# A change to a kernel

A Trainium2 kernel in raw Bass. Each change is traced through the code before it is run; then its result is given, and at the end why.

## The inputs

From the reference program:

~~~python
D_MODEL = 1024
BATCH = 1
SEQ = 1024
DEPTH = 1
DEC_BATCH = 8
DEC_SEQ = 1
PAST_LEN = 8192
PAGE_SIZE = 128
EPS = 1e-6
D_S5 = D_MODEL // 2
S5_GROUP_CH = 16
S5_GROUPS = D_S5 // S5_GROUP_CH
S5_STATE = 64
D_LRU = D_MODEL // 2
LRU_HEADS = 8
LRU_BW = D_LRU // LRU_HEADS
CONV_W = 4
LRU_C = 8.0
PEER_HEADS = 8
PEER_DQ = 256
PEER_DK = PEER_DQ // 2
N_KEYS = 128
N_EXPERTS = N_KEYS * N_KEYS
PEER_TOPK = 16
PEER_BLOCK = 128
D_IN = D_S5 + 2 * D_LRU + 2 * D_MODEL
SPLITS = (D_S5, D_S5 + D_LRU, D_S5 + 2 * D_LRU, D_S5 + 2 * D_LRU + D_MODEL)
kernel_name = "hybrid_s5_rglru_peer_step"
~~~

The reference program's inputs, by name, type and shape:

~~~text
x_prompt: float32 [1, 1024, 1024]
x_sample: float32 [8, 1, 1024]
state_s5_re: float32 [1, 8, 32, 64]
state_s5_im: float32 [1, 8, 32, 64]
state_lru_h: float32 [1, 8, 512]
state_conv: float32 [1, 8, 3, 512]
w_in: float32 [1, 1024, 3584]
s5_lam_re: float32 [1, 32, 64]
s5_lam_im: float32 [1, 32, 64]
s5_log_dt: float32 [1, 32]
s5_b_re: float32 [1, 32, 64, 16]
s5_b_im: float32 [1, 32, 64, 16]
s5_c_re: float32 [1, 32, 16, 64]
s5_c_im: float32 [1, 32, 16, 64]
s5_d: float32 [1, 512]
s5_w_glu: float32 [1, 512, 512]
s5_b_glu: float32 [1, 512]
conv_w: float32 [1, 4, 512]
conv_b: float32 [1, 512]
lru_w_a: float32 [1, 8, 64, 64]
lru_b_a: float32 [1, 8, 64]
lru_w_x: float32 [1, 8, 64, 64]
lru_b_x: float32 [1, 8, 64]
lru_lam: float32 [1, 8, 64]
w_proj_a: float32 [1, 512, 1024]
w_proj_b: float32 [1, 512, 1024]
w_out: float32 [1, 1024, 1024]
norm_mix: float32 [1, 1024]
norm_ffn: float32 [1, 1024]
peer_w_q: float32 [1, 1024, 2048]
peer_keys: float32 [1, 8, 2, 128, 128]
peer_u: float32 [1, 16384, 1024]
peer_v: float32 [1, 16384, 1024]
norm_final: float32 [1024]
~~~

## The kernel

This version passes the check below. Parts that the changes do not touch are left out, as marked.

~~~python
from contextlib import ExitStack
import numpy as np
import concourse.bass as bass
from concourse import mybir
F32 = mybir.dt.float32
U32 = mybir.dt.uint32
I32 = mybir.dt.int32
ALU = mybir.AluOpType
ACT = mybir.ActivationFunctionType
AX = mybir.AxisListType.X
P = 128
D = 1024
KT = D // P
SEQ = 1024
NS = 8
TOK = SEQ + NS
TILES = SEQ // P
# ... lines 18 to 24 stand in the diff
SJ = 16
CONV = 4
HEADS = 8
TOPK = 16
NKEY = 128
# ... lines 30 to 35 stand in the diff
BH = TOPK // PAIR
# ... lines 37 to 39 left out
UV = 8
PE4, DVE4 = 3, 1
SB_AT = 104
SA = PAIR * (SB_AT + 1)
# ... lines 44 to 63 stand in the diff
    return AT_PROJ + 6 * h + 4
def at_q(h):
    return AT_Q + 6 * h
# ... lines 67 to 84 left out
def need(engine, semaphore, value):
    if not isinstance(value, int) or value > 0:
        engine.wait_ge(semaphore, value)
def interleaved(steps, done):
    def upto(t):
        while done[0] < t:
            next(steps)
            done[0] += 1
# ... lines 93 to 99 left out
class Arena:
    def __init__(self, tensor, at=0):
        self.tensor, self.at = tensor, at
    def take(self, *dims, dt=F32):
        n = int(np.prod(dims))
        v = self.tensor[:, self.at:self.at + n]
        self.at += n
        if dt != F32:
            v = v.bitcast(dt)
        if len(dims) == 2:
            v = v.rearrange("p (a b) -> p a b", a=dims[0])
        elif len(dims) == 3:
            v = v.rearrange("p (a b c) -> p a b c", a=dims[0], b=dims[1])
        return v
def build(nc, i_, o_):
    with ExitStack() as ctx:
        ARENA = 53100
        arena = ctx.enter_context(nc.sbuf_tensor("arena", [P, ARENA], F32))
        psum = ctx.enter_context(nc.psum_tensor("psum", [P, 8, 512], F32))
# ... lines 119 to 122 left out
        def sem(name):
            return ctx.enter_context(nc.semaphore(name))
        T = Arena(arena)
        cosT = T.take(SJ, SEG)
        sinT = T.take(SJ, SEG)
        s5_at = T.at
# ... lines 129 to 138 stand in the diff
        nffn = ga.rearrange("p a b -> p (a b)")[:, 0:D]
        us_at = T.at
        uS = T.take(QT, N)
        xl = T.take(QT, N + CONV - 1)
        xc = T.take(QT, N)
        gy = T.take(QT, N)
        lru_at = T.at
        rT = T.take(QT, N)
        yS = T.take(QT, N)
# ... lines 148 to 161 left out
        ident = T.take(P)
        ones = T.take(P)
# ... lines 164 to 175 stand in the diff
        slru = T.take(QT, NS)
        dum = T.take(NS)
        convb, dskip, bglu = prm[:, 0:4], prm[:, 4:8], prm[:, 8:12]
        bgate, lam, sp4 = prm[:, 12:20], prm[:, 20:24], prm[:, 24:28]
        convw = prm[:, 28:40]
        convw3 = T.take(QT)
        ztmp = T.take(QT, 6)
        S = Arena(arena, s5_at)
        lre, lim, ldt, th = (S.take(SJ) for _ in range(4))
# ... lines 185 to 206 stand in the diff
        acc = [R.take(D) for _ in range(2)]
        dg = R.take(2 * PAIR, P)
# ... lines 209 to 215 left out
        g8 = R.take(TOPK)
        iS = R.take(HEADS, dt=U32)
# ... lines 218 to 233 stand in the diff
        si = K.take(4, 16, dt=U32)
        pos = K.take(2, 16, dt=U32)
# ... lines 236 to 240 left out
        const_ok = sem("const_ok")
        cz = sem("cz")
        halo_ok = sem("halo_ok")
        set_a = sem("set_a")
# ... lines 245 to 250 stand in the diff
        slot_in = [sem(f"slot_in{k}") for k in range(RING)]
# ... lines 252 to 255 left out
        unit = sem("unit")
        evac = sem("evac")
        conv_ok = sem("conv_ok")
        tanh_ok = sem("tanh_ok")
        lru_ok = sem("lru_ok")
        bu_ok = sem("bu_ok")
# ... lines 262 to 270 stand in the diff
        sq2_ok, ms2_ok, rt2_ok = sem("sq2_ok"), sem("ms2_ok"), sem("rt2_ok")
# ... lines 272 to 287 left out
        second_ok = sem("second_ok")
# ... lines 289 to 299 left out
        PB = [psum[:, 0, :], psum[:, 1, :]]
        SB = [psum[:, 2, :], psum[:, 3, :]]
        YB = [psum[:, 4, :], psum[:, 5, :]]
        OUTB = [PB, YB, SB]
        MIXB = [SB, YB]
        PV = psum[:, 6:8, :]
        PVf = PV.rearrange("p a b -> p (a b)")
        PS = psum[:, 4:6, :]
        PSf = PS.rearrange("p a b -> p (a b)")
        x2_at = [acc[0], x_tok[:, 0], x_tok[:, 1]]
# ... lines 310 to 315 stand in the diff
        @block.sync
        def _(sp):
# ... lines 318 to 321 left out
            def load_weights(l):
# ... lines 323 to 329 stand in the diff
            for l in range(RING):
                load_weights(l)
            sp.dma_start(bd, i_["lru_bd"]).then_inc(bd_in, 16)
            def wait(semaphore, value):
                sp.wait_ge(semaphore, value)
                sp.sem_inc(sp_at, 1)
            def load_x(c, last):
                wait(lru_ok, QT * (c + 1))
# ... lines 338 to 399 left out
        def _(pool):
            pool.memset(ident, 0.0).then_inc(cz, 1)
            pool.memset(ones, 1.0).then_inc(const_ok, 1)
            pool.memset(xl[:, :, 0:CONV - 1], 0.0).then_inc(halo_ok, 1)
# ... lines 404 to 410 stand in the diff
            def gather(r, column):
                pool.indirect_dma_start(uvring[:, r], None, i_["uv"],
                                        bass.IndirectOffsetOnAxis(column, 0)).then_inc(uv_in[r], 16)
            def gathers(c, first, last):
                for i in range(first, last):
                    if i < SLOT // 2 and i % TOPK == 0:
                        pool.wait_ge(idx_ok, HEADS * c + i // TOPK + 1)
                        pool.sem_inc(pool_at, 1)
# ... lines 419 to 444 left out
        def _(act):
            def af(out, in_, f, **kw):
                return nc.scalar.activation(out, in_, f, **kw)
# ... lines 448 to 494 left out
            def sample():
                act.wait_ge(sc_in, 32)
                for h in range(0, HEADS, PAIR):
# ... lines 498 to 503 left out
                    for k in range(PAIR):
                        af(w8[:, h + k], mk2, ACT.Copy, scale=wS[:, h + k:h + k + 1]).then_inc(w8_ok, 1)
            def sample_squares():
                act.wait_ge(adds_ok, 1)
                af(PSf[0:NS], x_tok[0:NS, 1], ACT.Square, accum_out=ss[0:NS, 0:1]).then_inc(sums_ok, 1)
# ... lines 509 to 514 stand in the diff
                    ins = af(en[0:rows, t], esh[0:rows, t], ACT.Exp, accum_out=esum[0:rows, t:t + 1])
# ... lines 516 to 531 stand in the diff
                    af(gy[:, q, 0:n], PB[q % 2][:, 0:n], ACT.Gelu_apprx_tanh).then_inc(evac, 1)
                for q in range(QT):
                    upto(at_gate(q))
                    for s, dst in ((0, rT), (1, iT)):
# ... lines 536 to 543 stand in the diff
                            af(rT[:, q, 0:n], rT[:, q, 0:n], ACT.Tanh, scale=sp4[:, q:q + 1])
                    elif m == 1:
                        act.drain()
                        af(sT[:, :, 0:n], rT[:, :, 0:n], ACT.Sqrt).then_inc(tanh_ok, 1)
# ... lines 548 to 560 stand in the diff
                    af(rT[:, q, 0:n], PB[q % 2][:, 0:n], ACT.Sigmoid, bias=bglu[:, q:q + 1]).then_inc(evac, 1)
                upto(AT_X2)
# ... lines 563 to 567 left out
                act.sem_inc(sq2_ok, 1)
# ... lines 569 to 583 left out
                for h in range(HEADS):
# ... lines 585 to 605 left out
                    if last:
                        act.dma_start(s8_dram[:, h, :], flat(sS8[0:NS])).then_inc(s8_out, 16)
# ... lines 608 to 610 left out
                if last:
                    act.wait_ge(s8_out, 16 * HEADS)
                    act.dma_start(flat(sS[0:NS * HEADS, 0:2]), s8_dram.rearrange("t h k -> (t h) k")).then_inc(s8_in, 16)
                    soft(HEADS * CH, NS * HEADS, 1)
# ... lines 615 to 627 stand in the diff
            chunk(CH - 1, CH - 2, True)
            for s, _ in enumerate(batches(CH - 1, OWN, BC + 5, None), OWN):
# ... lines 630 to 636 left out
        def _(dve):
            V = nc.vector
            def tt(out, a, b, op):
                return V.tensor_tensor(out, a, b, op)
            def ts(out, a, s1, s2=None, op0=ALU.mult, op1=ALU.add):
                if s2 is None:
                    return V.tensor_scalar(out, a, s1, None, op0)
                return V.tensor_scalar(out, a, s1, s2, op0, op1)
            def stt(out, a, s1, b, op0=ALU.mult, op1=ALU.add):
                return V.scalar_tensor_tensor(out=out, in0=a, scalar=s1, in1=b, op0=op0, op1=op1)
# ... lines 647 to 650 left out
            def norm_mean(c, n):
                dve.wait_ge(ss_ok, c + 1)
                ts(rstd[:, 0:n], SB[0][:, 0:n], 1.0 / D, EPS).then_inc(ms_ok, 1)
            def norm_scale(c, n):
# ... lines 655 to 657 left out
                for k in range(KT):
# ... lines 659 to 669 stand in the diff
            dve.drain()
            tt(mk2, mk2, mk, ALU.mult)
            dve.drain()
            dve.sem_inc(v_dve, 2 * DVE4)
# ... lines 674 to 742 left out
            chain(
                lambda: tt(zl[4], zl[4], zl[2], ALU.mult),
                lambda: ts(zl[4], zl[4], 2.0),
# ... lines 746 to 755 stand in the diff
                lambda: V.reciprocal(den, den),
                lambda: ts(e5, a_re, 1.0, None, ALU.subtract),
# ... lines 758 to 760 left out
                lambda: tt(fre, e3, den, ALU.mult),
                lambda: tt(e3, a_im, lre, ALU.mult),
# ... lines 763 to 801 stand in the diff
                                                    (sinT, (0, 1), (1, 0), ALU.add)):
                    tt(b4[0], small(p0, 0), small(p1, 1), ALU.mult)
                    tt(b4[1], small(p2, 0), small(p3, 1), ALU.mult)
# ... lines 805 to 815 stand in the diff
                ts(xc[:, q, 0:C], xl[:, q, 0:C], convw[:, q:q + 1], convb[:, q:q + 1])
# ... lines 817 to 821 left out
                if last:
# ... lines 823 to 866 stand in the diff
                n = N if last else C
                if q == 0:
                    dve.wait_ge(tanh_ok, c + 1)
                r, s, i, h = rT[:, q, 0:n], sT[:, q, 0:n], iT[:, q, 0:n], sT[:, q, 0:n]
                ts(r, r, 1.0, None, ALU.add)
                tt(i, i, xc[:, q, 0:n], ALU.mult)
                dve.drain()
                V.reciprocal(r, r)
                dve.drain()
                tt(s, s, r, ALU.mult)
                dve.drain()
                ts(r, r, 2.0, -1.0)
                stt(i, i, 2.0, s, ALU.mult, ALU.mult)
                dve.drain()
                V.tensor_tensor_scan(h[:, 0:C], r[:, 0:C], i[:, 0:C], lcar[:, q:q + 1], ALU.mult, ALU.add)
                if last:
                    tt(dum, r[:, C:N], slru[:, q], ALU.mult)
                    dve.drain()
                    tt(h[:, C:N], dum, i[:, C:N], ALU.add)
                dve.drain()
                V.tensor_copy(lcar[:, q:q + 1], h[:, C - 1:C])
                if last:
                    V.tensor_copy(slru[:, q], h[:, C:N])
# ... lines 890 to 900 stand in the diff
                SV, SI, IA = sv[0:rows, 0:K2], si[0:rows, 0:K2], iab[0:rows, 0:K2]
                X1, X2, CT, PO = cd[0:rows, 0:tiles], cd2[0:rows, 0:tiles], ct[0:rows, 0:tiles], pos[0:rows, 0:tiles]
# ... lines 903 to 1015 left out
            def sample_mean():
                dve.wait_ge(sums_ok, 1)
                ts(ss[0:NS, 0:1], ss[0:NS, 0:1], 1.0 / D, EPS).then_inc(fms_ok, 1)
            def sample_scale():
# ... lines 1020 to 1023 left out
                stt(x_tok[0:NS, 1], x_tok[0:NS, 1], ss[0:NS, 1:2], nfs[0:NS], ALU.mult, ALU.mult).then_inc(yos_ok, 1)
# ... lines 1025 to 1055 stand in the diff
                    tt(uS[:, q, 0:n], yS[:, q, 0:n], rT[:, q, 0:n], ALU.mult).then_inc(a_ok, 1)
                for m in range(KT):
# ... lines 1058 to 1063 left out
                    tt(hT[:, m, 0:n], A, B2, ALU.add).then_inc(mix_ok, 1)
# ... lines 1065 to 1083 left out
                for t, rn, r0 in rows_of(last):
                    stt(hn_at[t][0:rn], x2_at[t][0:rn], ss[0:rn, t:t + 1], nffn[0:rn], ALU.mult, ALU.mult).then_inc(hn_ok, 1)
                for h in range(HEADS):
                    upto(at_q(h))
                    dve.wait_ge(s_ev, HEADS * c + h + 1)
                    dve.sem_inc(dve_at, 1)
                    for third, _ in enumerate(topk(HEADS * c + h, P, 2, lambda t, h=h: gn[:, HEADS * t + h],
                                                   lambda t, h=h: idxn[:, HEADS * t + h])):
                        if third < 2:
                            upto(at_q(h) + 2 * third + 2)
                        if h == 1 and not last:
                            if third == 1:
                                norm_mean(c + 1, columns(c + 1))
                            elif third == 2:
                                norm_scale(c + 1, columns(c + 1))
                    dve.sem_inc(idx_ok, 1)
                upto(BC)
                if last:
                    dve.wait_ge(s8_in, 16)
                    for _ in topk(HEADS * CH, NS * HEADS, 1, lambda t: g8[0:NS * HEADS], lambda t: i8[0:NS * HEADS]):
                        pass
                    dve.sem_inc(i8_ok, 1)
# ... lines 1106 to 1119 left out
        def _(pe):
            mm = nc.tensor.matmul
            def norm_sum(c, n):
                pe.wait_ge(sq_ok, c + 1)
                for k in range(KT):
                    ins = mm(SB[0][:, 0:n], ones, ga[:, k, 0:n], start=(k == 0), stop=(k == KT - 1))
# ... lines 1126 to 1129 left out
            def project(c, u, l, rhs, k, n):
# ... lines 1131 to 1134 left out
                for t in range(k):
# ... lines 1136 to 1157 stand in the diff
                pe.wait_ge(dg_ok, BC * c + b + 1)
                for k in range(PAIR):
                    i = PAIR * b + k
                    if not on_dve(i):
                        j = i % (SLOT // 2)
                        for half in range(2):
                            at = D + 512 * half
                            ins = mm(PV[:, half], dg[:, PAIR * (b % 2) + k], uvring[:, i % UV, at:at + 512],
# ... lines 1166 to 1174 left out
            def sample():
                for h in range(HEADS):
                    pe.wait_ge(w8_ok, h + 1)
                    for half in range(2):
                        at = D + 512 * half
                        ins = mm(PS[0:NS, half], w8[:, h], uvring[:, (SA + h) % UV, at:at + 512],
                                 start=(h == 0), stop=(h == HEADS - 1))
                    ins.then_inc(vs_pe, 1)
            def chunk(c, cp, last):
# ... lines 1184 to 1189 left out
                for u in range(U_GATE, U_GA):
                    q, s = divmod(u - U_GATE, 2)
                    if s == 0:
                        upto(at_gate(q))
# ... lines 1194 to 1233 stand in the diff
                    upto(at_mix(m))
# ... lines 1235 to 1241 stand in the diff
                    for side, src in ((1, gy), (0, uS)):
                        for t in range(QT):
                            ins = mm(MIXB[m % 2][side][:, 0:n], w[:, 512 * side + P * t:512 * side + P * t + P],
                                     src[:, t, 0:n], start=(t == 0), stop=(t == QT - 1))
                    ins.then_inc(unit, 1)
                for k in range(KT):
# ... lines 1248 to 1252 left out
                    for t, rn, r0 in rows_of(last):
                        for half in range(2):
                            ins = mm(OUTB[t][half][0:rn], hT[:, k, r0:r0 + rn], w[:, 512 * half:512 * half + 512],
# ... lines 1256 to 1268 left out
                for h in range(HEADS):
# ... lines 1270 to 1275 left out
                    pe.wait_ge(evac, EVACS * c + 40 + 2 * h + 2)
# ... lines 1277 to 1279 left out
                    for t, rn, r0 in rows_of(last):
                        for s in range(2):
                            dst = SB[h % 2][0:rn, NKEY * s:NKEY * s + NKEY] if t == 2 else \
                                YB[h % 2][:, NKEY * (2 * t + s):NKEY * (2 * t + s) + NKEY]
# ... lines 1284 to 1298 stand in the diff
            chunk(0, None, False)
# ... lines 1300 to 1323 left out
    c_raw = np.zeros((P, 2, SJ, 32), np.float32)
    c_all = [states(a[n][0].transpose(0, 2, 1)) for n in ("s5_c_re", "s5_c_im")]
    for g2 in range(2):
# ... lines 1327 to 1335 left out
    ins = {
        "xT": chans(x), "x_tok": x, "w_in": w_in[order], "w_glu": tiles(a["s5_w_glu"][0]),
        "w_ab": np.concatenate([tiles(a["w_proj_a"][0]), tiles(a["w_proj_b"][0])], axis=2),
        "w_out": a["w_out"][0].reshape(KT, P, D),
        "lam_re": states(a["s5_lam_re"][0]), "lam_im": states(a["s5_lam_im"][0]),
        "log_dt": a["s5_log_dt"][0].reshape(SJ, 2).T,
# ... lines 1342 to 1352 left out
    ins = {f"in_{k}": np.ascontiguousarray(v) for k, v in ins.items()}
# ... lines 1354 to 1370 left out
~~~

## The check

Each version is built for the chip and then run in the instruction-level simulator with its race detector on. The run must end, and the outputs must be finite and agree with the reference within bounds. A version can fail by a data race, a semaphore race, a deadlock, NaN or inf, wrong values, a read of memory that it has not written, or a refusal by the build. The simulator fills memory that was never written with NaN and refuses most reads of bytes that still belong to an earlier tile. The race detector takes semaphore waits and drains, with what follows from them, as order. Queue order serves between TensorE's matmuls and transposes, except in the row-tile case below; on another engine it does not order a compute instruction's write after an earlier compute instruction's read, whatever the distance. It also counts as data races, when nothing orders them, two engines on one PSUM bank and 32-partition quadrant, reads included; two matmuls from different row tiles of one tiling mode into one bank and quadrant; and two Pool instructions in which different Q7 cores both read or both write the same 16 partitions, the cores being counted from each operand's start partition. A wait on an engine's compute instruction covers its earlier compute instructions. Most reads of SBUF or PSUM bytes last written under another tensor's name are refused, padding included.

## Change 1, to the kernel above

~~~diff
--- before.py
+++ after.py
@@ -18,7 +18,7 @@
 C = 256
 CH = SEQ // C
 N = C + NS
-SEG = 128
+SEG = 64
 EPS = 1e-6
 DB = 512
 QT = DB // P
@@ -30,6 +30,7 @@
 RING = 4
 SLOTS = 28 + 4 + 8 + 8 + 16
 NEG = -3.0e38
+CONSTS = 10
 PAIR = 2
 BT = HEADS * TOPK // PAIR
 BC = 2 * BT
@@ -44,20 +45,24 @@
 U_XL, U_U, U_YL, U_GATE, U_GA, U_GB, U_GLU, U_MIX, U_OUT, U_Q, UNITS = 0, 4, 8, 12, 20, 28, 36, 40, 48, 56, 72
 EVACS = 56
 AT_GATE, AT_S5, AT_LRU, AT_Y, AT_GLU, AT_MIX, AT_OUT, AT_X2, AT_TR, AT_PROJ, AT_Q = \
-    12, 14, 46, 51, 52, 55, 64, 72, 75, 76, 82
+    14, 17, 23, 25, 50, 53, 62, 71, 74, 75, 81
 SECOND_AT = 10
 def at_in(u):
-    return u
-def at_s5(j):
-    return AT_S5 + 2 * j
+    return 5 * u // 4
+def at_ga(m):
+    return 16 + 2 * m
+def at_s5(jp):
+    return AT_S5 + 4 * jp
+def at_y(q):
+    return AT_Y + 8 * q
 def at_gate(q):
     return AT_GATE + q // 2
 def at_lru(q):
-    return AT_LRU + 3 * q // 2
+    return AT_LRU + 8 * q
 def at_mix(m):
     return AT_MIX + m
 def at_out(k):
-    return AT_OUT + k
+    return AT_OUT + 9 * k // 8
 def at_proj(h, s):
     return AT_PROJ + 6 * h + 2 * s
 def at_scores(h):
@@ -129,10 +134,12 @@
         rc = T.take(2, C)
         rs = T.take(2, C)
         rv = T.take(2, C)
-        hb = T.take(3, 2, C)
+        hb = [T.take(2, 2, 2 * SEG + 1) for _ in range(2)]
         s5_end = T.at
-        bT = T.take(2, QT, P)
-        cT = T.take(2, SJ, 32)
+        wT = T.take(4 * QT, P)
+        cT = T.take(4, SJ, 32)
+        kT = T.take(2 * QT, P)
+        s0 = T.take(2, SJ, NS)
         hT = T.take(KT, N)
         ga = T.take(KT, N)
         gb = T.take(KT, N)
@@ -164,12 +171,13 @@
         bd = T.take(QT, 2, P)
         nmix = T.take(KT)
         prm = T.take(40)
-        mag = T.take(SJ)
+        mag, mag2 = T.take(SJ), T.take(SJ)
+        a_re, a_im = T.take(SJ), T.take(SJ)
         pre = T.take(2, SJ, NS)
         hS = T.take(2, SJ, NS)
         carr = T.take(2, SJ)
-        mid = T.take(2)
-        midt = T.take(2)
+        mid = T.take(2, 2)
+        midt = [T.take(2, 2) for _ in range(2)]
         lcar = T.take(QT)
         cSmp = T.take(QT, NS)
         sconv = T.take(QT, CONV - 1, NS)
@@ -185,22 +193,24 @@
         e0, e1, e2, e3, e4, e5 = (S.take(SJ) for _ in range(6))
         fre, fim = S.take(SJ), S.take(SJ)
         ei = S.take(SJ, dt=I32)
-        TA, TB = SEG // 16, 16
-        NT = TA + TB
+        TA, TB = SEG // 8, 8
+        NT = TA + TB + 1
         tau = S.take(NT)
         angles = S.take(2, SJ, NT)
         q0, q1 = angles[:, 0], angles[:, 1]
         q2 = S.take(SJ, NT)
         sc = S.take(2, SJ, NT)
         assert S.at <= s5_end
-        W = Arena(arena, lru_at)
+        W = Arena(arena, T.at)
         braw = W.take(2, SJ, 16)
-        bp = W.take(2, SJ, 32)
+        craw = W.take(2, SJ, 32)
+        bp = [W.take(2, SJ, 32) for _ in range(2)]
         b0, b1 = W.take(SJ, 16), W.take(SJ, 16)
-        s0 = W.take(2, SJ, NS)
-        HJ = SJ // 4
+        c0, c1 = W.take(SJ, 32), W.take(SJ, 32)
+        gre, gim, a2re, a2im = (W.take(SJ) for _ in range(4))
+        HJ = SJ // 2
         big, big2 = W.take(HJ, SEG), W.take(HJ, SEG)
-        assert W.at <= lru_at + 4 * QT * N
+        assert W.at <= T.at + UV * 2 * D
         R = Arena(arena, T.at)
         uvring = R.take(UV, 2 * D)
         hn = [R.take(D) for _ in range(2)]
@@ -218,16 +228,15 @@
         gS, accS, acS, wS = (R.take(HEADS) for _ in range(4))
         mk, mk2 = R.take(NS), R.take(NS)
         w8 = R.take(HEADS, NS)
-        sS = R.take(4, NKEY)
+        sS = xc.rearrange("p a b -> p (a b)")[:, 0:4 * NKEY].rearrange("p (a b) -> p a b", a=4)
         nfs = hT.rearrange("p a b -> p (a b)")[:, 0:D]
         ss = R.take(3)
         iota = R.take(16)
         assert R.at <= ARENA, R.at
         K = Arena(arena, s5_at)
         sM = K.take(4, NKEY)
-        cd = K.take(2, 256)
-        cd2 = K.take(2, 256)
         oh = K.take(4, 256)
+        cd, cd2 = oh[:, 0:2], oh[:, 2:4]
         sv = K.take(4, 16)
         ct, esh, en = K.take(2, 16), K.take(2, 16), K.take(2, 16)
         esum, ersum = K.take(2), K.take(2)
@@ -245,6 +254,7 @@
         set_b = sem("set_b")
         bp_ok = sem("bp_ok")
         bt_mm = sem("bt_mm")
+        wt_ok, kt_ok, s5_ok = sem("wt_ok"), sem("kt_ok"), sem("s5_ok")
         x_in = sem("x_in")
         tok_in = sem("tok_in")
         nf_in = sem("nf_in")
@@ -262,9 +272,8 @@
         bu_read = sem("bu_read")
         h_ok = sem("h_ok")
         y_mm = sem("y_mm")
-        y_ok = sem("y_ok")
         z_ok = sem("z_ok")
-        smp_mm, smp_ok = sem("smp_mm"), sem("smp_ok")
+        smp_mm = sem("smp_mm")
         a_ok = sem("a_ok")
         mix_ok = sem("mix_ok")
         x2_ok = sem("x2_ok")
@@ -310,6 +319,10 @@
         hn_at = [hn[0], hn1, hns]
         def flat(v):
             return v.rearrange("p a b -> p (a b)")
+        def halves(v):
+            return v.rearrange("p (r n) -> p r n", r=2)
+        def parities(v):
+            return v.rearrange("p (n r) -> p r n", r=2)
         def rows_of(last):
             return [(0, P, 0), (1, P, P)] + ([(2, NS, C)] if last else [])
         block = ctx.enter_context(nc.Block())
@@ -323,7 +336,7 @@
                 width = weights[l].shape[1]
                 sp.dma_start(ring[:, l % RING, 0:width], weights[l]).then_inc(slot_in[l % RING], 16)
             for name, dst in (("lam_re", lre), ("lam_im", lim), ("prm", prm), ("nmix", nmix), ("b_raw", braw),
-                              ("c_raw", cT), ("s5_0", s0), ("sconv", sconv), ("slru", slru), ("convw3", convw3)):
+                              ("c_raw", craw), ("s5_0", s0), ("sconv", sconv), ("slru", slru), ("convw3", convw3)):
                 sp.dma_start(dst, i_[name]).then_inc(par_in, 16)
             for g2 in range(2):
                 sp.dma_start(ldt[64 * g2:64 * g2 + 64, :], i_["log_dt"][g2].partition_broadcast(64)).then_inc(par_in, 16)
@@ -404,7 +417,11 @@
             pool.wait_ge(cz, 1)
             pool.affine_select(out=ident, in_=ident, compare_op=ALU.not_equal, fill=1.0, base=0,
                                pattern=[[-1, P]], channel_multiplier=1).then_inc(const_ok, 1)
-            for out, pattern, base, mult in ((tau[:, 0:TA], [[TB, TA]], 0, 0), (tau[:, TA:NT], [[1, TB]], 1, 0),
+            pool.memset(bp[0], 0.0).then_inc(const_ok, 1)
+            pool.memset(bp[1], 0.0).then_inc(const_ok, 1)
+            pool.memset(kT, 0.0).then_inc(const_ok, 1)
+            for out, pattern, base, mult in ((tau[:, 0:TA], [[2 * TB, TA]], 0, 0), (tau[:, TA:TA + TB], [[2, TB]], 2, 0),
+                                             (tau[:, TA + TB:NT], [[1, 1]], 1, 0),
                                              (iota, [[1, 16]], 0, 0), (mk, [[-16, NS]], 0, 1)):
                 pool.iota(out, pattern, base=base, channel_multiplier=mult,
                           allow_small_or_imprecise_dtypes=True).then_inc(const_ok, 1)
@@ -509,6 +526,15 @@
             def sample_root():
                 act.wait_ge(fms_ok, 1)
                 af(ss[0:NS, 1:2], ss[0:NS, 0:1], ACT.Sqrt).then_inc(frs_ok, 1)
+            def z(c, q, last, upto):
+                upto(at_y(q))
+                act.wait_ge(y_mm, SJ // 2 * c + 2 * q + 2)
+                if q == 0:
+                    need(act, second_ok, c)
+                ins = af(parities(yS[:, q, 0:C]), halves(YB[q % 2][:, 0:C]), ACT.Gelu_apprx_tanh)
+                if last:
+                    ins = af(yS[:, q, C:N], YB[q % 2][:, C:N], ACT.Gelu_apprx_tanh)
+                ins.then_inc(z_ok, 1)
             def soft(n, rows, tiles):
                 act.wait_ge(cs_ok, n + 1)
                 for t in range(tiles):
@@ -516,16 +542,28 @@
                 ins.then_inc(exp_ok, 1)
             def chunk(c, cp, last):
                 n = N if last else C
+                first = cp is None
                 upto = paced(batches, c, cp)
                 act.wait_ge(halo_ok, c + 1)
                 for q in range(QT):
                     upto(at_in(U_XL + q))
                     act.wait_ge(unit, UNITS * c + U_XL + q + 1)
                     af(xl[:, q, CONV - 1:CONV - 1 + n], PB[q % 2][:, 0:n], ACT.Copy).then_inc(evac, 1)
+                    if first and q == 1:
+                        act.wait_ge(set_a, 1)
+                        af(e1, e0, ACT.Tanh)
+                        af(ztmp[:, :, 1], ztmp[:, :, 0], ACT.Exp)
+                    if first and q == 3:
+                        act.drain()
+                        act.wait_ge(set_a, 2)
+                        af(sc, angles, ACT.Sin).then_inc(set_b, 1)
                 for q in range(QT):
                     upto(at_in(U_U + q))
                     act.wait_ge(unit, UNITS * c + U_U + q + 1)
-                    af(uS[:, q, 0:n], PB[q % 2][:, 0:n], ACT.Copy).then_inc(evac, 1)
+                    ins = af(halves(uS[:, q, 0:C]), parities(PB[q % 2][:, 0:C]), ACT.Copy)
+                    if last:
+                        ins = af(uS[:, q, C:N], PB[q % 2][:, C:N], ACT.Copy)
+                    ins.then_inc(evac, 1)
                 for q in range(QT):
                     upto(at_in(U_YL + q))
                     act.wait_ge(unit, UNITS * c + U_YL + q + 1)
@@ -536,8 +574,21 @@
                         act.wait_ge(unit, UNITS * c + U_GATE + 2 * q + s + 1)
                         af(dst[:, q, 0:n], PB[s][:, 0:n], ACT.Sigmoid,
                            bias=bgate[:, 4 * s + q:4 * s + q + 1]).then_inc(evac, 1)
+                if first:
+                    act.wait_ge(bt_mm, 1)
+                    for k, bank in enumerate(SB + YB):
+                        ins = af(flat(wT[:, QT * k:QT * k + QT]), bank, ACT.Copy)
+                    ins.then_inc(wt_ok, 1)
+                    act.wait_ge(bt_mm, 2)
+                    for k in range(4):
+                        r = slice(32 * k, 32 * k + 32)
+                        for d in range(2):
+                            ins = af(kT[r, QT * d:QT * d + QT, r], PV[r, d, 0:P].rearrange("p (q b) -> p q b", b=32), ACT.Copy)
+                    ins.then_inc(kt_ok, 1)
                 for m in range(2 * KT):
-                    upto(at_s5(m))
+                    if m >= 5 and m % 4 == 1:
+                        z(c, (m - 5) // 4, last, upto)
+                    upto(at_ga(m))
                     if m == 0:
                         act.drain()
                         for q in range(QT):
@@ -548,13 +599,7 @@
                     act.wait_ge(unit, UNITS * c + U_GA + m + 1)
                     dst = (ga if m < KT else gb)[:, m % KT, 0:n]
                     af(dst, PB[m % 2][:, 0:n], ACT.Sigmoid).then_inc(evac, 1)
-                for q in range(QT):
-                    upto(AT_Y)
-                    act.wait_ge(y_ok, QT * c + q + 1)
-                    af(yS[:, q, 0:C], yS[:, q, 0:C], ACT.Gelu_apprx_tanh).then_inc(z_ok, 1)
-                if last:
-                    act.wait_ge(smp_ok, 2)
-                    af(yS[:, :, C:N], yS[:, :, C:N], ACT.Gelu_apprx_tanh).then_inc(z_ok, 1)
+                z(c, QT - 1, last, upto)
                 upto(AT_GLU)
                 for q in range(QT):
                     act.wait_ge(unit, UNITS * c + U_GLU + q + 1)
@@ -615,13 +660,7 @@
             act.sem_inc(sum_ok, 1)
             norm_squares(0, C)
             norm_root(0, C)
-            act.wait_ge(set_a, 1)
-            af(e1, e0, ACT.Tanh)
-            af(ztmp[:, :, 1], ztmp[:, :, 0], ACT.Exp)
-            act.drain()
-            act.wait_ge(set_a, 2)
-            af(sc, angles, ACT.Sin).then_inc(set_b, 1)
-            act.wait_ge(const_ok, 6)
+            act.wait_ge(const_ok, CONSTS)
             chunk(0, None, False)
             with act.Fori(0, CH - 2) as cp:
                 chunk(cp + 1, cp, False)
@@ -659,11 +698,10 @@
                     stt(hT[:, k, 0:n], hT[:, k, 0:n], nmix[:, k:k + 1], rstd[:, 0:n], ALU.mult, ALU.mult).then_inc(hT_ok, 1)
             dve.memset(carr, 0.0)
             dve.memset(lcar, 0.0)
-            dve.memset(bp, 0.0)
             dve.wait_ge(par_in, 16 * 12)
             norm_mean(0, C)
             norm_scale(0, C)
-            dve.wait_ge(const_ok, 6)
+            dve.wait_ge(const_ok, CONSTS)
             ts(mk2, mk, 0.0, None, ALU.is_ge)
             dve.drain()
             ts(mk, mk, 16.0, None, ALU.is_lt)
@@ -746,10 +784,11 @@
                 lambda: tt(zl[4], zl[4], zl[5], ALU.add),
                 lambda: ts(sp4, zl[4], 4.0),
             )
-            a_re, a_im, den = e0, e1, e2
+            den = e2
             chain(
-                lambda: tt(a_re, mag, sc[:, 1, :, TA], ALU.mult),
-                lambda: tt(a_im, mag, sc[:, 0, :, TA], ALU.mult),
+                lambda: tt(a_re, mag, sc[:, 1, :, TA + TB], ALU.mult),
+                lambda: tt(a_im, mag, sc[:, 0, :, TA + TB], ALU.mult),
+                lambda: tt(mag2, mag, mag, ALU.mult),
                 lambda: tt(e3, lre, lre, ALU.mult),
                 lambda: tt(e4, lim, lim, ALU.mult),
                 lambda: tt(den, e3, e4, ALU.add),
@@ -763,39 +802,32 @@
                 lambda: tt(e4, e5, lim, ALU.mult),
                 lambda: tt(e3, e3, e4, ALU.subtract),
                 lambda: tt(fim, e3, den, ALU.mult),
+                lambda: tt(e3, a_re, fre, ALU.mult),
+                lambda: tt(e4, a_im, fim, ALU.mult),
+                lambda: tt(gre, e3, e4, ALU.subtract),
+                lambda: tt(e3, a_re, fim, ALU.mult),
+                lambda: tt(e4, a_im, fre, ALU.mult),
+                lambda: tt(gim, e3, e4, ALU.add),
+                lambda: tt(a2re, mag2, sc[:, 1, :, TA], ALU.mult),
+                lambda: tt(a2im, mag2, sc[:, 0, :, TA], ALU.mult),
             )
             def over(a, n):
                 return a.unsqueeze(2).to_broadcast([P, SJ, n])
-            for part, (x, y, op) in enumerate(((0, 1, ALU.subtract), (1, 0, ALU.add))):
-                tt(b0, over(fre, 16), braw[:, x], ALU.mult)
-                tt(b1, over(fim, 16), braw[:, y], ALU.mult)
-                dve.drain()
-                for g2 in range(2):
-                    r = slice(64 * g2, 64 * g2 + 64)
-                    tt(bp[r, part, :, 16 * g2:16 * g2 + 16], b0[r], b1[r], op)
-                dve.drain()
-            ts(cT[:, 1], cT[:, 1], -1.0)
-            dve.drain()
+            ts(craw[:, 1], craw[:, 1], -1.0)
+            for dst, fr, fi in ((bp[0], gre, gim), (bp[1], fre, fim)):
+                for part, (x, y, op) in enumerate(((0, 1, ALU.subtract), (1, 0, ALU.add))):
+                    tt(b0, over(fr, 16), braw[:, x], ALU.mult)
+                    tt(b1, over(fi, 16), braw[:, y], ALU.mult)
+                    dve.drain()
+                    for g2 in range(2):
+                        r = slice(64 * g2, 64 * g2 + 64)
+                        tt(dst[r, part, :, 16 * g2:16 * g2 + 16], b0[r], b1[r], op)
+                    dve.drain()
             dve.sem_inc(bp_ok, 1)
-            for part, (x, y, op) in enumerate(((0, 1, ALU.subtract), (1, 0, ALU.add))):
-                w0, w1 = b0[:, :, 0:NS], b1[:, :, 0:NS]
-                tt(w0, over(a_re, NS), s0[:, x], ALU.mult)
-                tt(w1, over(a_im, NS), s0[:, y], ALU.mult)
-                dve.drain()
-                tt(pre[:, part], w0, w1, op)
-                dve.drain()
-            for q in range(QT):
-                for k in range(CONV - 1):
-                    if k == 0:
-                        ts(cSmp[:, q], sconv[:, q, 0], convw[:, q:q + 1], convb[:, q:q + 1])
-                    else:
-                        V.scalar_tensor_tensor(out=cSmp[:, q], in0=sconv[:, q, k], scalar=convw[:, 4 * k + q:4 * k + q + 1],
-                                               in1=cSmp[:, q], op0=ALU.mult, op1=ALU.add)
-                    dve.drain()
-            for quarter in range(SJ // HJ):
-                js = slice(HJ * quarter, HJ * quarter + HJ)
+            for half in range(SJ // HJ):
+                js = slice(HJ * half, HJ * half + HJ)
                 def small(part, axis, js=js):
-                    v = sc[:, part, js, 0:TA] if axis == 0 else sc[:, part, js, TA:NT]
+                    v = sc[:, part, js, 0:TA] if axis == 0 else sc[:, part, js, TA:TA + TB]
                     return v.unsqueeze(3 if axis == 0 else 2).to_broadcast([P, HJ, TA, TB])
                 b4 = [x.rearrange("p j (a b) -> p j a b", a=TA) for x in (big, big2)]
                 for dst, (p0, p1), (p2, p3), op in ((cosT, (1, 1), (0, 0), ALU.subtract),
@@ -805,11 +837,34 @@
                     dve.drain()
                     tt(dst[:, js], big, big2, op)
                     dve.drain()
-            dve.wait_ge(bt_mm, 1)
-            for part in range(2):
-                V.tensor_copy(flat(bT[:, part]), SB[part])
-            dve.drain()
-            dve.sem_inc(bp_ok, 1)
+            def c_tables():
+                for r, (ar, ai) in enumerate(((a_re, a_im), (a2re, a2im))):
+                    for part, (x, y, op) in enumerate(((0, 1, ALU.add), (1, 0, ALU.subtract))):
+                        tt(c0, over(ar, 32), craw[:, x], ALU.mult)
+                        tt(c1, over(ai, 32), craw[:, y], ALU.mult)
+                        dve.drain()
+                        tt(cT[:, 2 * r + part], c0, c1, op)
+                        dve.drain()
+                dve.wait_ge(kt_ok, 1)
+                for q in range(QT):
+                    stt(kT[:, q], ident, dskip[:, q:q + 1], kT[:, q])
+                dve.drain()
+                dve.sem_inc(s5_ok, 1)
+            def sample_states():
+                w0, w1 = [flat(v)[:, 0:SJ * NS].rearrange("p (a b) -> p a b", b=NS) for v in (rc, rs)]
+                for part, (x, y, op) in enumerate(((0, 1, ALU.subtract), (1, 0, ALU.add))):
+                    tt(w0, over(a_re, NS), s0[:, x], ALU.mult)
+                    tt(w1, over(a_im, NS), s0[:, y], ALU.mult)
+                    dve.drain()
+                    tt(pre[:, part], w0, w1, op)
+                    dve.drain()
+                for q in range(QT):
+                    for k in range(CONV - 1):
+                        if k == 0:
+                            ts(cSmp[:, q], sconv[:, q, 0], convw[:, q:q + 1], convb[:, q:q + 1])
+                        else:
+                            stt(cSmp[:, q], sconv[:, q, k], convw[:, 4 * k + q:4 * k + q + 1], cSmp[:, q])
+                        dve.drain()
             def conv(c, q, last):
                 n = N if last else C
                 dve.wait_ge(evac, EVACS * c + U_XL + q + 1)
@@ -823,44 +878,51 @@
                     stt(xc[:, q, C:N], xl[:, q, 3 + C:3 + N], convw3[:, q:q + 1], cSmp[:, q])
                     dve.drain()
                 dve.sem_inc(conv_ok, 1)
-            def by_seg(v):
-                return v.rearrange("p a (s t) -> p (a s) t", t=SEG)
-            def s5(c, j):
-                bu = SB[j % 2].rearrange("p (a t) -> p a t", t=SEG)
-                h = hb[:, j % 3]
-                cos4 = cosT[:, j].unsqueeze(1).to_broadcast([P, 4, SEG])
-                sin4 = sinT[:, j].unsqueeze(1).to_broadcast([P, 4, SEG])
-                cosE, sinE = cosT[:, j, SEG - 1:SEG], sinT[:, j, SEG - 1:SEG]
-                m = mag[:, j:j + 1].to_broadcast([P, SEG])
-                dve.wait_ge(bu_ok, SJ * c + j + 1)
-                tt(by_seg(rc), bu, cos4, ALU.mult)
-                tt(by_seg(rs), bu, sin4, ALU.mult).then_inc(bu_read, 1)
-                dve.drain()
-                tt(rv[:, 0], rc[:, 0], rs[:, 1], ALU.add)
-                tt(rv[:, 1], rc[:, 1], rs[:, 0], ALU.subtract)
-                dve.drain()
+            def s5(c, jp):
+                js = slice(2 * jp, 2 * jp + 2)
+                bu = psum[:, 2:4, 0:C].rearrange("p j (a t) -> p j a t", t=SEG)
+                h = hb[jp % 2]
+                by4 = [v.rearrange("p j (a t) -> p j a t", t=SEG) for v in (rc, rs, rv)]
+                by2 = [v.rearrange("p j (a s t) -> p j a s t", a=2, s=2) for v in (rc, rs, rv)]
+                cos4, sin4 = [v[:, js].unsqueeze(2).to_broadcast([P, 2, 4, SEG]) for v in (cosT, sinT)]
+                cosE, sinE = [v[:, js, SEG - 1].unsqueeze(2).to_broadcast([P, 2, 2]) for v in (cosT, sinT)]
+                rc2, rs2, rv2 = [[v[:, :, 2 * SEG * k:2 * SEG * k + 2 * SEG] for k in range(2)] for v in (rc, rs, rv)]
+                dve.wait_ge(bu_ok, SJ // 2 * c + jp + 1)
+                tt(by4[0], bu, cos4, ALU.mult)
+                tt(by4[1], bu, sin4, ALU.mult).then_inc(bu_read, 1)
+                dve.drain()
+                tt(rv2[0], rc2[0], rs2[1], ALU.add)
+                tt(rv2[1], rc2[1], rs2[0], ALU.subtract)
+                dve.drain()
+                def scan(k, part, jj, start):
+                    j = 2 * jp + jj
+                    v = by2[2][:, jj, part, k]
+                    V.tensor_tensor_scan(v, mag2[:, j:j + 1].to_broadcast([P, SEG]), v, start, ALU.mult, ALU.add)
                 for part in range(2):
-                    V.tensor_tensor_scan(rv[:, part, 0:SEG], m, rv[:, part, 0:SEG], carr[:, part, j:j + 1], ALU.mult, ALU.add)
-                dve.drain()
-                g = [rv[:, part, SEG - 1:SEG] for part in range(2)]
-                ts(midt[:, 0:1], g[1], sinE)
-                ts(midt[:, 1:2], g[0], sinE)
-                dve.drain()
-                stt(mid[:, 0:1], g[0], cosE, midt[:, 0:1], ALU.mult, ALU.subtract)
-                stt(mid[:, 1:2], g[1], cosE, midt[:, 1:2], ALU.mult, ALU.add)
+                    for jj in range(2):
+                        scan(0, part, jj, carr[:, part, 2 * jp + jj:2 * jp + jj + 1])
+                dve.drain()
+                end = by2[2][:, :, :, 0, SEG - 1]
+                tt(midt[0], end, cosE, ALU.mult)
+                tt(midt[1], end, sinE, ALU.mult)
+                dve.drain()
+                tt(mid[:, :, 0], midt[0][:, :, 0], midt[1][:, :, 1], ALU.subtract)
+                tt(mid[:, :, 1], midt[0][:, :, 1], midt[1][:, :, 0], ALU.add)
                 dve.drain()
                 for part in range(2):
-                    V.tensor_tensor_scan(rv[:, part, SEG:C], m, rv[:, part, SEG:C], mid[:, part:part + 1], ALU.mult, ALU.add)
-                dve.drain()
-                tt(by_seg(rc), by_seg(rv), cos4, ALU.mult)
-                tt(by_seg(rs), by_seg(rv), sin4, ALU.mult)
-                dve.drain()
-                if j >= 3:
-                    dve.wait_ge(y_mm, SJ * c + j - 2)
-                tt(h[:, 0], rc[:, 0], rs[:, 1], ALU.subtract)
-                tt(h[:, 1], rc[:, 1], rs[:, 0], ALU.add)
-                dve.drain()
-                V.tensor_copy(carr[:, :, j:j + 1], h[:, :, C - 1:C])
+                    for jj in range(2):
+                        scan(1, part, jj, mid[:, jj, part:part + 1])
+                dve.drain()
+                tt(by4[0], by4[2], cos4, ALU.mult)
+                tt(by4[1], by4[2], sin4, ALU.mult)
+                if jp >= 2:
+                    dve.wait_ge(y_mm, SJ // 2 * c + jp - 1)
+                V.tensor_copy(h[:, :, :, 0], carr[:, :, js])
+                dve.drain()
+                tt(h[:, 0, :, 1:2 * SEG + 1], rc2[0], rs2[1], ALU.subtract)
+                tt(h[:, 1, :, 1:2 * SEG + 1], rc2[1], rs2[0], ALU.add)
+                dve.drain()
+                V.tensor_copy(carr[:, :, js], h[:, :, :, 2 * SEG])
                 dve.drain()
                 dve.sem_inc(h_ok, 1)
             def lru(c, q, last):
@@ -890,11 +952,6 @@
                 tt(gy[:, q, 0:n], gy[:, q, 0:n], h, ALU.mult)
                 dve.drain()
                 dve.sem_inc(lru_ok, 1)
-            def y_tile(c, q):
-                if q == 0:
-                    need(dve, second_ok, c)
-                dve.wait_ge(y_mm, SJ * c + 4 * q + 4)
-                stt(yS[:, q, 0:C], uS[:, q, 0:C], dskip[:, q:q + 1], YB[q % 2][:, 0:C]).then_inc(y_ok, 1)
             def topk(n, rows, tiles, weights, experts):
                 K2 = 2 * tiles
                 src, M, O = sS[0:rows, 0:K2], sM[0:rows, 0:K2], oh[0:rows, 0:K2]
@@ -1025,31 +1082,25 @@
             def chunk(c, cp, last):
                 n = N if last else C
                 upto = paced(batches, c, cp)
+                if last:
+                    sample_states()
                 for q in range(QT):
                     upto(at_in(U_XL + q) + 1)
                     conv(c, q, last)
                 if not last:
                     V.tensor_copy(xl[:, :, 0:3], xl[:, :, C:C + 3]).then_inc(halo_ok, 1)
-                for j in range(SJ):
-                    upto(at_s5(j))
-                    s5(c, j)
-                    if j >= 6 and j % 4 == 2:
-                        y_tile(c, (j - 6) // 4)
-                for q in range(QT):
-                    upto(at_lru(q))
-                    lru(c, q, last)
-                    if last and q == QT - 1:
-                        dve.wait_ge(smp_mm, 4)
-                        tt(hS.rearrange("p a b c -> p (a b c)"), pre.rearrange("p a b c -> p (a b c)"), SB[0][:, 0:2 * SJ * NS],
-                           ALU.add).then_inc(smp_ok, 1)
-                upto(AT_Y)
-                y_tile(c, QT - 1)
+                if cp is None:
+                    c_tables()
+                for jp in range(SJ // 2):
+                    upto(at_s5(jp))
+                    s5(c, jp)
+                    if jp % 2 == 1:
+                        upto(at_lru(jp // 2))
+                        lru(c, jp // 2, last)
                 if last:
-                    dve.wait_ge(smp_mm, 5)
-                    for q in range(QT):
-                        stt(yS[:, q, C:N], uS[:, q, C:N], dskip[:, q:q + 1], SB[1][:, NS * q:NS * q + NS])
-                    dve.drain()
-                    dve.sem_inc(smp_ok, 1)
+                    dve.wait_ge(smp_mm, 4)
+                    tt(hS.rearrange("p a b c -> p (a b c)"), pre.rearrange("p a b c -> p (a b c)"), SB[0][:, 0:2 * SJ * NS],
+                       ALU.add)
                 upto(AT_GLU + 2)
                 for q in range(QT):
                     dve.wait_ge(evac, EVACS * c + U_GLU + q + 1)
@@ -1136,22 +1187,49 @@
                     ins = mm(PB[u % 2][:, 0:n], w[:, P * t:P * t + P], rhs[:, t, 0:n], start=(t == 0), stop=(t == k - 1))
                 ins.then_inc(unit, 1)
             def s5_in(c, j):
-                o = 32 * (j % 4)
-                if j >= 2:
-                    pe.wait_ge(bu_read, SJ * c + j - 1)
-                pe.wait_ge(evac, EVACS * c + U_U + j // 4 + 1)
+                o, q, jp = 32 * (j % 4), j // 4, j // 2
+                if j % 2 == 0 and jp >= 1:
+                    pe.wait_ge(bu_read, SJ // 2 * c + jp)
+                pe.wait_ge(evac, EVACS * c + U_U + q + 1)
                 for part in range(2):
-                    ins = mm(SB[j % 2][:, C * part:C * part + C], bT[o:o + 32, part, j // 4], uS[o:o + 32, j // 4, 0:C],
-                             start=True, stop=True)
-                ins.then_inc(bu_ok, 1)
-            def s5_out(c, j):
-                o, q = 32 * (j % 4), j // 4
-                pe.wait_ge(h_ok, SJ * c + j + 1)
-                if j % 4 == 0 and q >= 2:
-                    pe.wait_ge(y_ok, QT * c + q - 1)
-                for part in range(2):
-                    ins = mm(YB[q % 2][o:o + 32, 0:C], cT[:, part, j], hb[:, j % 3, part], start=(part == 0), stop=(part == 1))
+                    for r in range(2):
+                        ins = mm(SB[j % 2][:, 2 * SEG * part:2 * SEG * part + 2 * SEG], wT[o:o + 32, QT * (2 * r + part) + q],
+                                 uS[o:o + 32, q, 2 * SEG * r:2 * SEG * r + 2 * SEG], start=(r == 0), stop=(r == 1))
+                if j % 2 == 1:
+                    ins.then_inc(bu_ok, 1)
+            def s5_out(c, jp, n):
+                q = jp // 2
+                if jp % 2 == 0:
+                    if q >= 2:
+                        pe.wait_ge(z_ok, QT * c + q - 1)
+                    mm(YB[q % 2][:, 0:n], kT[:, q], uS[:, q, 0:n], start=True, stop=False)
+                    mm(YB[q % 2][:, 2 * SEG:C], kT[:, QT + q], uS[:, q, 0:2 * SEG], start=False, stop=False)
+                pe.wait_ge(h_ok, SJ // 2 * c + jp + 1)
+                for jj in range(2):
+                    j = 2 * jp + jj
+                    o = 32 * (j % 4)
+                    for part in range(2):
+                        if n > C:
+                            mm(YB[q % 2][o:o + 32, C:N], cT[:, part, j], s0[:, part, j], start=False, stop=False)
+                        for r in range(2):
+                            ins = mm(YB[q % 2][o:o + 32, 2 * SEG * r:2 * SEG * r + 2 * SEG], cT[:, 2 * r + part, j],
+                                     hb[jp % 2][:, part, jj, 0:2 * SEG], start=False, stop=(part == 1 and r == 1))
                 ins.then_inc(y_mm, 1)
+            def tables():
+                pe.wait_ge(bp_ok, 1)
+                pe.wait_ge(const_ok, CONSTS)
+                for k, bank in enumerate(SB + YB):
+                    for j in range(SJ):
+                        o = 32 * (j % 4)
+                        ins = mm(bank[o:o + 32, P * (j // 4):P * (j // 4) + P], bp[k // 2][:, k % 2, j], ident, start=True, stop=True)
+                ins.then_inc(bt_mm, 1)
+                for d in range(2):
+                    for j in range(SJ):
+                        o, at = 32 * (j % 4), 32 * (j // 4)
+                        for part in range(2):
+                            ins = mm(PV[o:o + 32, d, at:at + 32], bp[1 - d][:, part, j], craw[:, part, j],
+                                     start=(part == 0), stop=(part == 1))
+                ins.then_inc(bt_mm, 1)
             def values(c, b):
                 if b % BT == 0:
                     pe.wait_ge(sum_ok, 2 * c + b // BT + 1)
@@ -1194,40 +1272,34 @@
                         pe.wait_ge(conv_ok, QT * c + q + 1)
                     pe.wait_ge(evac, EVACS * c + u - 1)
                     mm(PB[u % 2][:, 0:n], bd[:, q, s], xc[:, q, 0:n], start=True, stop=True).then_inc(unit, 1)
-                if isinstance(c, int) and c == 0:
-                    pe.wait_ge(bp_ok, 2)
+                if cp is None:
+                    tables()
+                    pe.wait_ge(wt_ok, 1)
                 s5_in(c, 0)
                 for m in range(2 * KT):
-                    upto(at_s5(m))
+                    upto(at_ga(m))
                     if m < SJ - 1:
                         s5_in(c, m + 1)
                     project(c, U_GA + m, U_YL + 4 + m, hT, KT, n)
-                    if m >= 2:
-                        s5_out(c, m - 2)
-                upto(at_s5(SJ))
-                s5_out(c, SJ - 2)
-                s5_out(c, SJ - 1)
+                    if m >= 2 and m % 2 == 0:
+                        if cp is None and m == 2:
+                            pe.wait_ge(s5_ok, 1)
+                        s5_out(c, m // 2 - 1, n)
+                upto(at_ga(SJ))
+                s5_out(c, SJ // 2 - 1, n)
                 if last:
-                    pe.wait_ge(bu_read, SJ * (c + 1))
+                    pe.wait_ge(bu_read, SJ // 2 * (c + 1))
                     for r in range(4):
                         if r:
                             pe.wait_ge(smp_mm, r)
                         for part in range(2):
                             for j in range(r, SJ, 4):
                                 at = NS * (SJ * part + j)
-                                ins = mm(SB[0][:, at:at + NS], bT[32 * r:32 * r + 32, part, j // 4],
+                                ins = mm(SB[0][:, at:at + NS], wT[32 * r:32 * r + 32, QT * (2 + part) + j // 4],
                                          uS[32 * r:32 * r + 32, j // 4, C:N], start=True, stop=True)
                         ins.then_inc(smp_mm, 1)
-                    upto(AT_Y)
-                    pe.wait_ge(smp_ok, 1)
-                    for j in range(SJ):
-                        o, q = 32 * (j % 4), j // 4
-                        for part in range(2):
-                            ins = mm(SB[1][o:o + 32, NS * q:NS * q + NS], cT[:, part, j], hS[:, part, j],
-                                     start=(part == 0), stop=(part == 1))
-                    ins.then_inc(smp_mm, 1)
                 upto(AT_GLU)
-                pe.wait_ge(z_ok, QT * (c + 1) + (1 if last else 0))
+                pe.wait_ge(z_ok, QT * (c + 1))
                 for q in range(QT):
                     project(c, U_GLU + q, 28 + q, yS, QT, n)
                 for m in range(KT):
@@ -1235,7 +1307,6 @@
                     w = slot(c, 32 + m)
                     if m == 0:
                         pe.wait_ge(lru_ok, QT * (c + 1))
-                        pe.wait_ge(y_ok, QT * (c + 1))
                         pe.wait_ge(a_ok, QT * (c + 1))
                     if m >= 2:
                         pe.wait_ge(mix_ok, KT * c + m - 1)
@@ -1284,15 +1355,8 @@
                             ins = mm(dst, qT[:, s, r0:r0 + rn], kb[:, h % 2, s], start=True, stop=True)
                     ins.then_inc(s_mm, 1)
                 upto(BC)
-            pe.wait_ge(const_ok, 6)
+            pe.wait_ge(const_ok, CONSTS)
             norm_sum(0, C)
-            pe.wait_ge(bp_ok, 1)
-            for part in range(2):
-                for j in range(SJ):
-                    o = 32 * (j % 4)
-                    ins = mm(SB[part][o:o + 32, P * (j // 4):P * (j // 4) + P], bp[:, part, j], ident,
-                             start=True, stop=True)
-            ins.then_inc(bt_mm, 1)
             pe.wait_ge(bd_in, 16)
             pe.wait_ge(par_in, 16 * 12)
             pe.sem_inc(v_pe, 2 * PE4)
~~~

### Trace

1. Hunks in order.
   - Constants: SEG 64, CONSTS 10, new pacing numbers.
   - Buffers: hb becomes two buffers of [2,2,129]; wT, cT, kT and s0 are in T; mag2, a_re and a_im persist.
   - Scratch W moves over uvring; sS becomes a view of xc; cd and cd2 become views of oh.
   - Semaphores: wt_ok, kt_ok and s5_ok added; y_ok and smp_ok removed.
   - Pool: three memsets and a third tau iota.
   - ACT: z reads YB directly; uS is split by parity; wT and kT are copied out.
   - DVE: new tables, s5 by pairs, lru interleaved after odd pairs, y_tile removed.
   - PE: s5_in, s5_out, tables, samples, and the GLU and mix waits.

2. Is CONSTS right? Pool increments const_ok for `ones`, the affine_select, three memsets, three tau iotas, `iota` and `mk`: 1+1+3+3+2 = 10. It agrees.

3. Does W fit? braw 512, craw 1024, bp 2048, b0/b1 512, c0/c1 1024, four small 64, big/big2 2·8·64 = 1024, about 6208 words against UV·2·D = 16384. Gathers write there only after `idx_ok`, which DVE raises in topk, after c_tables. PE's reads of bp and craw are covered by bt_mm, then kt_ok, then DVE. T grows by under 900 words while R gives back 512. ARENA has a printed assert, and the whole sum cannot be formed from the printed lines.

4. Is the algebra right? y at an even position needs C·a·h plus (CB+D)u. An odd one needs C·a²·h plus C·a·B·u_even plus (CB+D)u_odd. cT rows 0,1 hold C·a and rows 2,3 C·a². kT[q] gets bp[1]·craw plus ident·dskip; kT[QT+q] gets bp[0], which is built from gre and gim = a·f. craw[1] is negated first, and the ADD/SUBTRACT pairs in c_tables match that sign. The sample columns use C·a·s0 plus kT, which is the same sum. Values agree.

5. PSUM flags in s5_out: `mm(YB[q % 2][:, 0:n], kT[:, q], ..., start=True)` covers 128 partitions and all used columns; everything later has start=False. The Trainium skill's PSUM page says a first_mm clears the bank's bits in the written quadrants and sets those of its columns, so the rest accumulate. In s5_in, part 0 is finished (r=0, r=1) before part 1 starts and clears bits, so nothing is lost.

6. Row tiles in s5_in: j=0 writes SB[0] from row 0, j=1 writes SB[1] from row 32, and j=2 returns to SB[0] from row 64 after `bu_read >= 1`. j=14 waits for 7. The sample loop waits on smp_mm between row groups. No pair of row tiles is unordered in one bank.

7. YB reuse: q=2 waits z_ok 4c+1, incremented after z(0) read YB[0]; q=3 waits 4c+2. z(0) at m=5 waits y_mm 8c+2, from s5_out(1) at PE m=4. PE m=4 needs only earlier evacuations, and ACT has evacuated m=4 before z(0). No cycle there. At the end, z(3) waits 8c+8 from s5_out(7).

8. hb reuse: jp=2 waits y_mm 8c+1, covering s5_out(0); jp=7 waits 8c+6, covering s5_out(5), the last reader of hb[1]. The carr copy reads before a drain, and carr is rewritten after another. These close.

9. First chunk: ACT copies SB and YB after bt_mm 1 while PE writes PV, in other banks. PE waits wt_ok before s5_in, and s5_ok before s5_out. DVE reaches c_tables after the four convs that PE's gates need, so kt_ok can arrive.

10. sS over xc: ACT writes scores only after s_mm, which follows PE's wait on lru_ok, so lru's xc reads have ended. The conv of the next chunk is on DVE after topk and its drains. The cd/oh alias rests on topk lines that are left out.

11. What did the removed y_tile carry? Formerly DVE ran all four lru calls, then y_tile(3), then y_ok, then ACT's Gelu and z_ok, then PE's GLU. So GLU, and ACT's write of `rT[:, q, 0:n]`, came after every lru. Now DVE runs `s5(c, 7)`, which ends in `dve.sem_inc(h_ok, 1)`, and only then `lru(c, 3, last)`. Is lru(3) ordered before ACT's GLU sigmoid into rT[:,3]?

12. Run it for c=0. h_ok reaches 8 before lru(3). PE s5_out(7) waits `h_ok >= 8` and raises y_mm to 8. ACT z(3) waits y_mm 8 and raises z_ok to 4. PE waits `z_ok >= QT * (c + 1)` = 4 and issues GLU q=0..3, raising unit to 40. ACT waits unit 40 and runs `af(rT[:, q, 0:n], PB[q % 2][:, 0:n], ACT.Sigmoid, ...)` with q=3. Meanwhile lru(3) does `ts(r, r, 1.0, ...)`, `V.reciprocal(r, r)`, `ts(r, r, 2.0, -1.0)` and the scan's read, with r = rT[:, 3].

13. Does another wait close it? rT[:,0..2] belong to lru(0..2), before s5(7) and drained, so those are safe. For q=3, the printed lru_ok wait on PE is at mix m=0, after all four GLU units. The evac waits come from ACT itself. tanh_ok runs from ACT to DVE, the wrong way. Pacing by batches has no earlier chunk to serve at cp=None. The only other route is SP: load_x waits `lru_ok`, and that could hold back the load of weight slot 31 if it stands before it in SP's queue. Those lines are left out; nothing printed shows it.

14. The other lru buffers are safe: gy is read in mix after lru_ok, xc after PE's later waits, and x_tok loads wait on lru_ok. DVE's own multiply by rT comes after lru(3) on its queue with drains.

15. Weighing: tables, flags, counts and bank hand-overs hold. What stands is rT[:,3], written by ScalarE's GLU sigmoid and read and written by VectorE's lru(3), with no printed wait between them since the y_ok link went. It is met in chunk 0 on every schedule, as a question of order rather than of timing. The forecast is a data race in SBUF; the unseen order of SP's loads is the main doubt.

Verdict before the run: it fails with a data race (chance of passing: 33 in 100).

### Result

The version failed with a data race.

~~~text
RaceCondition: Single-core race (core 0)
WRITE(arena) without proper synchronization with prior op READ(arena) which is DVE instruction #381, but this WRITE is only synchronized with DVE instructions through #374.
Prior Instruction I-9333 : DVE TensorScalarPtr out=[dt.float32@arena_set+24524:[[53100, 128], [1, 256]]] in=[dt.float32@arena_set+21356:[[53100, 128], [1, 256]], dt.float32@arena_set+31099:[[53100, 128], [1, 1]], dt.float32@arena_set+23468:[[53100, 128], [1, 256]]] op0=AluOpType.mult reverse0=False op1=AluOpType.add reverse1=False apply_transpose=False is_tensor_scalar_addr=False is_scalar_tensor_tensor=True is_tensor_tensor_scan=True negate_second_output=False 
Current Instruction I-4064 : ACT Activation wait:S[unit]>=40 out=[dt.float32@arena_set+21356:[[53100, 128], [1, 256]]] in=[dt.float32@psum_set+512:[[4096, 128], [1, 256]], dt.float32@arena_set+30447:[[53100, 128], [1, 1]], 1, 0] func=ActivationFunctionType.Sigmoid  update:S[evac]++1
~~~

## Trying a fix

Steps 11 to 13 found this fault. DVE instruction #381 is the scan in `lru(0, 3)`, reading `rT[:, 3]` at 21356; ACT's sigmoid after `unit` 40 overwrites it, ordered only through #374. ACT must wait for `lru_ok`, whose increment follows lru's final drain.

~~~diff
--- before.py
+++ after.py
@@ -602,4 +602,5 @@
                 z(c, QT - 1, last, upto)
                 upto(AT_GLU)
+                act.wait_ge(lru_ok, QT * (c + 1))
                 for q in range(QT):
                     act.wait_ge(unit, UNITS * c + U_GLU + q + 1)
~~~

The wait orders every GLU write of rT after all four lru calls of its chunk. No cycle shows: lru(3) needs tanh_ok and pacing point 47, and ACT has passed both at AT_GLU, 50. Later lru_ok increments follow the counted ones on DVE. No space or count changes. The remaining risk is a fault that the first race hid, such as the oh aliases in topk or the hS output, whose lines are left out. Chance of passing: 72 in 100.

The patched version deadlocked.

~~~text
DeadlockException: Deadlock detected!
simulate(): machine quiescent with 15 timeline(s) still parked — deadlock:
  Core 0: ACT waits for DVE, DVE waits for ACT.
  The program has branches, so an instruction said to be still to come may never run.
  Core 0: ACT is stuck at I-5852 (Activation, kernel.py:464): ms_ok (Sem123) is 2 and must be >= 3. DVE I-11481 (TensorScalarPtr, kernel.py:684) would add 1, but comes 2 instructions after I-11477, where DVE is stuck.
  Core 0: DVE is stuck at I-11477 (TensorScalarPtr, kernel.py:686): w_ok (Sem168) is 60 and must be >= 61. ACT I-4492 (Activation, kernel.py:464) adds 1 on each pass of its loop, and ACT is stuck in that loop at I-5852; 175 more instructions would add to it.
[cut]
~~~

### A second try, on top of the first

The first try's cause stands: the race is gone, and a pacing fault that it hid shows. ACT waits for ms_ok 3, the norm_mean of chunk 2. DVE reaches it in chunk 1 at h 1, third 1, after `upto(at_q(h) + 2 * third + 2)`, but stops two instructions earlier in an stt that needs w_ok 61, which ACT issues only after its root. The message is cut after this pair. The change moved that point from 92 to 91. DVE takes one item in four and a batch holds two, so its accumulates fall on alternate batches. The odd shift of AT_PROJ and AT_Q likely puts ACT's root just before the needed weight; ACT's point is left out. Restoring 76 and 82 returns both sides together. AT_TR and earlier points were passed in chunk 1.

~~~diff
--- before.py
+++ after.py
@@ -46,5 +46,5 @@
 EVACS = 56
 AT_GATE, AT_S5, AT_LRU, AT_Y, AT_GLU, AT_MIX, AT_OUT, AT_X2, AT_TR, AT_PROJ, AT_Q = \
-    14, 17, 23, 25, 50, 53, 62, 71, 74, 75, 81
+    14, 17, 23, 25, 50, 53, 62, 71, 74, 76, 82
 SECOND_AT = 10
 def at_in(u):
~~~

The head phase gets its earlier passing points, so ACT should issue the weight for item 61 before its root. The last paced topk point is 82 + 42 + 4 = 128, equal to BC, as before the change. Only two batch steps now lie between AT_TR and AT_PROJ; no buffer or semaphore count moves. The parity account rests on left-out lines, and the last chunk has not yet been exercised, so another hidden fault remains possible. Chance of passing: 72 in 100.

The patched version passed the check.

The run confirms that the wait and the restored 76 and 82 suffice together; it was not run on a chip. It does not prove the parity account, which guessed at ACT's left-out point for the root. The 61 in the message is a count of `w_ok`; which item it stands for rests on left-out lines. The patch cures both faults. It gives up the one-step shift of AT_PROJ and AT_Q, and the overlap of ACT's GLU sigmoids for q = 0 to 2 with `lru(c, 3, last)`. Waiting only at q = 3 would also order the racing pair.

## Why change 1 failed

In the kernel before the change, all four `lru` calls preceded `y_tile(c, QT - 1)`, whose `y_ok` gated the Gelu and so GLU. The rule, that an order between ACT and DVE needs a chain of waits or drains, is the checker's. The Trainium skill's architecture page calls unsynchronised concurrent access to the same memory a real hazard, so a chip could overwrite `r` before the scan reads it (not run).

The deadlock has another rule. Where two engines wait on each other, at least one has to issue what the other needs before its own wait in program order. DVE ran its paced batches up to `at_q(1) + 4` before `norm_mean`, and one of them needed a weight that ACT issues after its root. With AT_PROJ and AT_Q at 76 and 82 the two orders fit again. Why one step decides it rests on left-out batch lines.

The trace in hindsight. Steps 11 to 13 decided the race: the lost `y_ok` link, and the chain from `h_ok` to `unit` that replaced it.

Step 7 is false in "PE m=4 needs only earlier evacuations": `s5_out(1)` also waits `h_ok` >= 8c + 2. That is raised by `s5(1)`, so no cycle follows.

The trace missed the deadlock. Step 1 names the new pacing numbers, but no step runs the head phase of chunk 1 through them. Step 13 looks at pacing only for `cp=None`, where no earlier chunk's batches are served.

Step 10 rested on left-out topk and score lines, and step 13's pacing remark and SP doubt also rested on left-out lines. The first result settles that no such route ordered the pair. The sums in steps 2 and 3 recount to 10 and 6208, and T's growth to 832.

To carry over. When a change moves a consumer's signal earlier or removes a block such as `y_tile`, list every buffer that the old chain of waits also protected. Then trace each later writer of those buffers back to the last reader and writer, and each later reader back to the last writer. When it also moves pacing points such as AT_Q, compare on each pair of engines the batch work that comes before each wait, because one step can close a cycle.
